# A change to a kernel

A Trainium2 kernel in raw Bass for eight cores. Each change is traced through the code before it is run; then its result is given, and at the end why.

## The inputs

From the reference program:

~~~python
D_MODEL = 2048
BATCH = 1
SEQ = 8192
DEPTH = 1
DEC_BATCH = 32
DEC_SEQ = 4
PAST_LEN = 16384
D_MIX = D_MODEL
D_ATTN = D_MIX // 2
D_CHUNK = D_MIX - D_ATTN
HEAD_DIM = 64
N_HEADS_A = D_ATTN // HEAD_DIM
CHUNK = 128
GROUP_WIDTH_B = 128
N_GROUPS_B = D_CHUNK // GROUP_WIDTH_B
DILATIONS = ((128, 1), (512, 4), (2048, 16))
MAX_WINDOW = 2048
BLOCK = 128
ROPE_THETA = 10000.0
EPS = 1e-6
NEG_INF = -1e30
SPLITS = (D_ATTN, 2 * D_ATTN, 3 * D_ATTN, 4 * D_ATTN, 4 * D_ATTN + D_CHUNK, 4 * D_ATTN + 2 * D_CHUNK)
D_IN = 4 * D_ATTN + 3 * D_CHUNK
def setup_inputs(seed: int = 0) -> dict:
    key = jax.random.key(seed)
    ks = jax.random.split(key, 14)
    wb = min(MAX_WINDOW, PAST_LEN)
    nrm = jax.random.normal
    f32 = jnp.float32
    return {
        'x_prompt': nrm(ks[0], (BATCH, SEQ, D_MODEL), f32),
        'x_sample': nrm(ks[1], (DEC_BATCH, DEC_SEQ, D_MODEL), f32),
        'cache_k': nrm(ks[2], (DEPTH, DEC_BATCH, wb, N_HEADS_A, HEAD_DIM), f32),
        'cache_v': nrm(ks[3], (DEPTH, DEC_BATCH, wb, N_HEADS_A, HEAD_DIM), f32),
        'norm_g': 1.0 + 0.02 * nrm(ks[4], (DEPTH, D_MODEL), f32),
        'w_in': nrm(ks[5], (DEPTH, D_MODEL, D_IN), f32) * D_MODEL ** -0.5,
        'ln_g': 1.0 + 0.02 * nrm(ks[6], (DEPTH, D_CHUNK), f32),
        'ln_b': 0.02 * nrm(ks[7], (DEPTH, D_CHUNK), f32),
        'w_s': nrm(ks[8], (DEPTH, N_GROUPS_B, CHUNK, CHUNK), f32) * CHUNK ** -0.5,
        'b_s': 1.0 + 0.02 * nrm(ks[9], (DEPTH, N_GROUPS_B, CHUNK), f32),
        'w_out': nrm(ks[10], (DEPTH, D_MIX, D_MODEL), f32) * D_MIX ** -0.5,
        'final_g': 1.0 + 0.02 * nrm(ks[11], (D_MODEL,), f32),
    }
~~~

## The kernel

This version passes the check below. Parts that the changes do not touch are left out, as marked.

~~~python
import numpy as np
from contextlib import ExitStack
import concourse.bass as bass
import concourse.mybir as mybir
from concourse.bass_utils import run_bass_kernel_spmd
F32, BF16 = mybir.dt.float32, mybir.dt.bfloat16
AF = mybir.ActivationFunctionType
ALU = mybir.AluOpType
AX = mybir.AxisListType
NCORES = 8
D = 2048
DIN = 7168
TOWN = 1024
THALO = 2048
EPS = 1e-6
SCALE = 0.125
C_Q, C_K, C_V, C_GA, C_U, C_VC, C_GB = 0, 1024, 2048, 3072, 4096, 5120, 6144
def sl(start, n, step):
    return slice(start, start + (n - 1) * step + 1, step)
class Arena:
    def __init__(self, ap, nwords):
        self.ap = ap
        self.n = nwords
        self.p = 0
    def f32(self, n):
        self.p = (self.p + 15) // 16 * 16
        a = self.ap[:, self.p:self.p + n]
        self.p += n
        assert self.p <= self.n, ("arena overflow", self.p, self.n)
        return a
    def bf(self, n):
        assert n % 2 == 0
        return self.f32(n // 2).bitcast(BF16)
def blk_rows(n):
    if n < 24:
        return 128, (n % 8) * 128
    return 16, 1024
PIECES = [C_K, C_K + 512, C_V, C_V + 512, C_VC, C_VC + 512, C_U, C_U + 512, C_Q, C_Q + 512]
SLOT = [1, 2, 0, 3, 1, 2, 0, 1, 2, 0]
SLOT_USE = [SLOT[:p].count(SLOT[p]) for p in range(10)]
PREV_PIECE = [max([q for q in range(p) if SLOT[q] == SLOT[p]], default=None) for p in range(10)]
CBLK = [24] + list(range(16, 24))
TSPLIT = ((0, 352), (352, 344), (696, 344))
def tile_list():
    def nat(n, p):
        return (p, n, blk_rows(n)[1], blk_rows(n)[0])
    out = [nat(n, p) for p in range(4) for n in range(8)]
    out += [nat(n, p) for n in range(8, 20) for p in range(4)]
    out += [nat(n, p) for p in range(4) for n in range(20, 25)]
    out += [nat(n, p) for n in CBLK for p in (4, 5)]
    out += [(p, cb, t0, nt) for p in (6, 7) for cb in range(4) for (t0, nt) in TSPLIT]
    out += [nat(n, p) for p in (8, 9) for n in range(16, 25)]
    return out
TILES = tile_list()
NT = len(TILES)
LAST_OF_P = [max(k for k, t in enumerate(TILES) if t[0] == p) for p in range(10)]
FIRST_OF_P = [min(k for k, t in enumerate(TILES) if t[0] == p) for p in range(10)]
ROPES = [k for k, t in enumerate(TILES) if t[0] in (0, 1, 8, 9)]
ROPE_OF = {k: r for r, k in enumerate(ROPES)}
NKR = sum(1 for k in ROPES if TILES[k][0] < 2)
KVT = [k for k, t in enumerate(TILES) if t[0] < 4]
VSCR = [k for k in KVT if TILES[k][0] >= 2 and TILES[k][1] < 24]
VSCR_OF = {k: i for i, k in enumerate(VSCR)}
OWN = [k for k in KVT if TILES[k][1] >= 16]
OWN_OF = {k: i for i, k in enumerate(OWN)}
OWNK = [k for k in OWN if TILES[k][0] < 2]
OWNV = [k for k in OWN if TILES[k][0] >= 2]
LAST_READ = {n: max(k for k in KVT if TILES[k][1] == n) for n in range(25)}
LAST_ROPE_OF_BLK = {n: max(ROPE_OF[k] for k in KVT if TILES[k][1] == n and TILES[k][0] < 2) for n in range(25)}
MULS = [k for k, t in enumerate(TILES) if t[0] in (6, 7)]
MUL_OF = {k: q for q, k in enumerate(MULS)}
FIRST_MID = next(k for k, t in enumerate(TILES) if t[1] == 8)
GCOLS = [('b', 0), ('b', 1)]
# ... lines 74 to 76 left out
GTILES = [(kind, c, t0, nt) for (kind, c) in GCOLS for (t0, nt) in TSPLIT]
NG = len(GTILES)
GPIECES = [(kind, 2 * q) for q in range(4) for kind in ('b', 'a')]
GPIECE_LAST = [max(g for g, t in enumerate(GTILES) if t[0] == kind and t[1] in (c, c + 1)) for (kind, c) in GPIECES]
def order_p():
    ev = [('W', 0), ('W', 1)]
    st = dict(x=0, s=0, t=0, fr=0)
    def build(n):
        while st['x'] <= min(n + 2, 24):
            ev.append(('X', st['x']))
            st['x'] += 1
            if st['x'] <= 2:
                ev.append(('S', st['s']))
                st['s'] += 1
        while st['s'] <= min(n + 1, 24):
            ev.append(('S', st['s']))
            st['s'] += 1
        ev.append(('T', n))
        st['t'] = n + 1
    roped = []
    muls = []
    for k, (p, b, t0, nt) in enumerate(TILES):
# ... lines 99 to 144 left out
        if k >= FIRST_OF_P[6] + 4 and muls:
            ev.append(('D', muls.pop(0)))
            if len(muls) > 1:
                ev.append(('D', muls.pop(0)))
        if k == FIRST_OF_P[7]:
            ev.append(('TQ', 0))
    while roped:
        ev.append(('F', ROPE_OF[roped.pop(0)]))
    return ev
ORDERP = order_p()
def order_a():
    ss = [(0, 0), (1, 0)]
    for it in range(32):
        ss += [(it, 1), (it, 2), (it, 3), (it, 4)]
        if it % 2 == 1 and it + 3 < 32:
            ss.append((it // 2 + 2, 0))
    chunks = [(g, j) for g in range(NG - 3) for j in range(16)]
    ev, pos, gpos, late, made = [], 2, 0, [], 0
    for u in range(160):
        h, i = u // 20, u % 20
        if h >= 1 and i == 0:
            ev.append(('QZ', h))
        ev.append(('QK', u))
        if made < len(late) and late[made][0] <= u:
            ev.append(('GY', late[made][1]))
            made += 1
        n = len(chunks) * (u + 1) // 160
        while gpos < n:
            g, j = chunks[gpos]
            m = min(n - gpos, 16 - j)
            ev.append(('G', g, j, j + m))
            gpos += m
            if j + m == 16:
                ev.append(('GE', g))
                late.append((u + 1, g))
        if u >= 2:
            ev.append(('PV', u - 2))
        if h >= 1 and i == 1:
            ev.append(('XC', h - 1))
        if h >= 1 and i == 2:
            ev.append(('FIN', h - 1))
        if late and made and not (h >= 1 and i in (1, 2)):
            ev.append(('GM', late.pop(0)[1]))
            made -= 1
        if h >= 1 and i == 4:
            ev.append(('WO', h - 1))
        if u >= 1 and u % 10 != 9 and pos < len(ss):
            ev.append(('SS',) + ss[pos])
            pos += 1
            if pos == len(ss):
                ev.append(('WO', 8))
        if gpos >= 16 * (GPIECE_LAST[5] + 1) and ('WO', 9) not in ev:
            ev.append(('WO', 9))
    ev += [('PV', 158), ('PV', 159), ('XC', 7)]
    ev += [('GY', g) for _, g in late[made:]]
    ev += [('GM', g) for _, g in late]
    for g in range(NG - 3, NG):
        ev += [('G', g, 0, 16), ('GE', g), ('GY', g)]
        if g == NG - 3:
            ev.append(('FIN', 7))
    ev += [('GM', g) for g in range(NG - 3, NG)]
    assert pos == len(ss), (pos, len(ss))
    order = [e[0] + str(e[1]) for e in ev if e[0] in ('GE', 'GY', 'GM')]
    assert all(order.index('GY%d' % g) < order.index('GE%d' % (g + 1)) for g in range(NG - 1))
    return ev
ORDERA = order_a()
def build_program():
    nc = bass.Bass("TRN2", target_bir_lowering=False)
    def din(name, shape, dt=F32):
        return nc.dram_tensor(name, list(shape), dt, kind="ExternalInput").ap()
    def dout(name, shape, dt=F32):
        return nc.dram_tensor(name, list(shape), dt, kind="ExternalOutput").ap()
# ... lines 217 to 242 left out
    kscr = nc.dram_tensor("kscr", [4, 1024, 1024], BF16, kind="Internal").ap()
    cvscr = nc.dram_tensor("cvscr", [4, 1024, 1024], BF16, kind="Internal").ap()
    woscr = nc.dram_tensor("woscr", [D, D], BF16, kind="Internal").ap()
    vscr = nc.dram_tensor("vscr", [3072, 8 * 192], BF16, kind="Internal").ap()
    w_in_v = w_in.rearrange("(j p) c -> p j c", p=128)
    w_out_v = woscr.rearrange("(j p) c -> p j c", p=128)
    NW = 53200
    with ExitStack() as es:
        arena_t = es.enter_context(nc.sbuf_tensor("arena", [128, NW], F32))
        ps = es.enter_context(nc.psum_tensor("ps", [128, 4096], F32))
        psb = ps[:, :].bitcast(BF16)
        def sem(name):
            return es.enter_context(nc.semaphore(name))
        def sems(name, n):
            return [sem("%s%d" % (name, i)) for i in range(n)]
        A = Arena(arena_t, NW)
        ident = A.bf(128)
# ... lines 260 to 263 left out
        KT = A.bf(8 * 3072).rearrange("p (h t) -> p h t", h=8)
# ... lines 265 to 267 left out
        QTA = A.bf(8 * 1040).rearrange("p (h t) -> p h t", h=8)
        CT = A.bf(8 * 1040).rearrange("p (h t) -> p h t", h=8)
# ... lines 270 to 280 left out
        A.p = aq_mark
# ... lines 282 to 286 left out
        A.p = aq_mark
# ... lines 288 to 291 left out
        A.p = s3_mark
# ... lines 293 to 301 left out
        A.p = s3_mark
# ... lines 303 to 308 left out
        A.p = wm_mark
        mtab = A.bf(5 * 512).rearrange("p (m f) -> p m f", m=5)
        masks = A.bf(288).rearrange("p (b m q) -> p b m q", b=4, m=9)
        QsBD = A.bf(4 * 8 * 8).rearrange("p (b h q) -> p b h q", b=4, h=8)
# ... lines 313 to 318 left out
        A.p = ln_mark
        Vt = A.bf(37 * 192).rearrange("p (m c) -> p m c", m=37)
        KTsP = A.bf(8 * 128).rearrange("p (h t) -> p h t", h=8)
        A.p = s3_mark
        PTf = [A.bf(512) for _ in range(3)]
        QZ = A.bf(2 * 1024).rearrange("p (e t) -> p e t", e=2)
        KTc = [A.bf(8 * 128).rearrange("p (m c) -> p m c", m=8) for _ in range(2)]
        rD = A.f32(1024)
        gx = A.f32(352)
        gc = A.f32(352)
        gy = [A.bf(352) for _ in range(3)]
        assert A.p <= wm_mark
        wg_marks = [r_mark + 4096, r_mark + 6144, r_mark + 8192]
        WG = []
        for a in wg_marks:
            A.p = a
            WG.append(A.bf(16 * 256).rearrange("p (j c) -> p j c", j=16))
        Kc, Vc, WoK = [], [], []
        for a in (r_mark + 10240, r_mark + 2048):
            A.p = a
            Kc.append(A.bf(8 * 256).rearrange("p (m c) -> p m c", m=8))
            Vc.append(A.bf(8 * 256).rearrange("p (m c) -> p m c", m=8))
            A.p = a
            WoK += [A.bf(2048), A.bf(2048)]
        A.p = wg_marks[2]
        WoG = [A.bf(2048), A.bf(2048)]
        A.p = r_mark
        XYc = [A.f32(1024) for _ in range(2)]
        A.p = xnT_mark
# ... lines 348 to 350 left out
        A.p = ln_mark
        fgb = A.f32(2048)
        def wo_rows(j):
            if 8 <= j < 15:
                return [KT[:, j - 8, 0:1024], KT[:, j - 8, 1024:2048]]
            if j == 15 or j < 2:
                a = {15: 0, 0: 2, 1: 4}[j]
                return [KT[:, a, 2048:3072], KT[:, a + 1, 2048:3072]]
            r = WoK[j - 2] if j < 6 else WoG[j - 6]
            return [r[:, 0:1024], r[:, 1024:2048]]
        XY = ps[:, 0:2048].rearrange("p (e t) -> p e t", e=2)
        pkt = psb[:, 7 * 1024:7 * 1024 + 512].rearrange("p (m c) -> p m c", m=4)
        pSs = [ps[:, 7 * 512 + 256 + 96 * i:7 * 512 + 256 + 96 * i + 72].rearrange("p (m q) -> p m q", m=9) for i in range(2)]
        pNs = [ps[:, 7 * 512 + 256 + 96 * i + 72:7 * 512 + 256 + 96 * i + 80] for i in range(2)]
        pDs = [ps[:, 7 * 512 + 256 + 96 * i + 80:7 * 512 + 256 + 96 * i + 88] for i in range(2)]
        s_const = sem("const_in")
        s_gbc = sem("gbc_in")
        s_xin = sems("x_in", 2)
# ... lines 369 to 378 left out
        s_nat = sem("nat_full")
# ... lines 380 to 400 left out
        s_vcn = sem("vc_norm_done")
# ... lines 402 to 410 left out
        s_qs = sem("qsbd_done")
        s_vin = sems("v_in", 3)
# ... lines 413 to 426 left out
        s_pt = sem("pt_done")
        s_pv = sem("pv_done")
        s_ln = sem("ln_done")
        s_rd = sem("rd_done")
        s_fm = sem("fin_mul_done")
        s_kc = sems("kc_in", 2)
        s_vc = sems("vc_in", 2)
        s_strs = sem("s_tr_done")
        s_ktc = sem("s_ktc_done")
        s_sqk = sem("s_qk_done")
        s_sexp = sem("s_exp_done")
        s_sm = sem("s_mask_done")
        s_ssum = sem("s_sum_done")
        s_spv = sem("s_pv_done")
        s_srd = sem("s_rd_done")
        s_sos = sem("s_os_done")
        s_sout = sem("s_out_done")
        s_wo = sems("wo_in", 16)
        s_pck = sem("cache_k_cast")
        s_pcv = sem("cache_v_cast")
        s_pcw = sem("w_out_cast")
# ... lines 448 to 457 left out
        def x_src(n):
            if n < 16:
                return x_halo[n * 128:(n + 1) * 128, :]
            return x_own[(n - 16) * 128:(n - 15) * 128, :] if n < 24 else x_samp[:, :]
        def own_src(b):
            return x_own[b * 128:(b + 1) * 128, :] if b < 8 else x_samp[:, :]
        def own_rows(b):
            return 128 if b < 8 else 16
        def nbank(k):
            return ps[:, (4 + k % 2) * 512:(5 + k % 2) * 512]
        def pst_of(n):
            return psb[:, (n % 2) * 2048:(n % 2 + 1) * 2048].rearrange("p (j t) -> p j t", j=16)
        def pk_of(r):
            s = r % 2
            return psb[:, (6 + s) * 1024:(6 + s) * 1024 + 512].rearrange("p (i t) -> p i t", i=4)
        def rope_bufs(r):
            s = r % 2
            return (raw[s], rt[s], rtmp[s], rob[s]) if r < NKR else (rawq[s], rtq[s], rtmpq[s], robq[s])
        def rope_tab(k):
            p, n, t0, nt = TILES[k]
            return tabs[n % 8] if p < 2 else tabq[:, n - 16, :]
        def rope_dst(k):
            p, n, t0, nt = TILES[k]
            h4 = 4 * (p % 2)
            if p >= 8:
                return QTA[:, h4:h4 + 4, t0:t0 + nt]
            if n == 24:
                return KTs[:, h4:h4 + 4, 0:16]
            lt = n * 128 if n < 16 else 2048 + t0
            return KT[:, h4:h4 + 4, lt:lt + 128]
        def mix_ps(pos):
            return ps[:, (pos % 2) * 1024:(pos % 2) * 1024 + 8 * own_rows((pos - 1) % 9)].rearrange("p (g t) -> p g t", g=8)
        def ps_unit(u):
            return ps[:, (4 + u % 2) * 512:(5 + u % 2) * 512]
        def gbank(g):
            return ps[:, 6 * 512:6 * 512 + GTILES[g][3]]
        def gpiece(g):
            kind, c, t0, nt = GTILES[g]
            return GPIECES.index((kind, c // 2 * 2)), 128 * (c % 2)
# ... lines 497 to 523 left out
        def unit_mask(u):
            i = u % 20
            return mtab[:, 0 if i < 4 else 1 if i == 4 else 2 if i < 12 else 3 if i < 16 else 4, :]
        def tensor_program(E):
            E.wait_ge(s_const, 32)
            for ev in ORDERP:
                if ev[0] == 'T':
# ... lines 531 to 537 left out
                    for j in range(16):
                        ins = E.transpose(out=pst[:, j, 0:nt], in_=xn[n % 2][0:nt, j * 128:(j + 1) * 128], identity=ident[0:nt, 0:nt])
                    ins.then_inc(s_tr, 1)
                elif ev[0] == 'N':
                    k = ev[1]
# ... lines 543 to 549 left out
                    W = Wst[SLOT[p]]
                    for j in range(16):
                        if p in (6, 7):
                            ins = E.matmul(out=nbank(k)[:, 0:nt], lhsT=W[:, j, b * 128:(b + 1) * 128], rhs=xnT[:, j, t0:t0 + nt], start=(j == 0), stop=(j == 15))
                        else:
                            ins = E.matmul(out=nbank(k)[0:nt, :], lhsT=xnT[:, j, t0:t0 + nt], rhs=W[:, j, :], start=(j == 0), stop=(j == 15))
                    ins.then_inc(s_nat, 1)
                elif ev[0] == 'F':
                    r = ev[1]
# ... lines 559 to 563 left out
                    for i in range(4):
                        ins = E.transpose(out=pk[:, i, 0:nt], in_=rope_bufs(r)[3][0:nt, i * 128:(i + 1) * 128], identity=ident[0:nt, 0:nt])
                    ins.then_inc(s_ktr, 1)
                elif ev[0] == 'M':
                    pos = ev[1]
# ... lines 569 to 572 left out
                    else:
                        E.wait_ge(s_vcn, pos)
                    E.wait_ge(s_wm, 32)
                    if pos >= 2:
                        E.wait_ge(s_mixd, pos - 1)
                    for g in range(8):
                        if b < 8:
                            ins = E.matmul(out=mix_ps(pos)[:, g, :], lhsT=vcn[:, b, g * 128:(g + 1) * 128], rhs=WmT[:, g, :], start=True, stop=True)
                        else:
                            ins = E.matmul(out=mix_ps(pos)[:, g, :], lhsT=vcn[0:16, 8, g * 128:(g + 1) * 128], rhs=WmS[0:16, g, :], start=True, stop=True)
                    ins.then_inc(s_mix, 1)
            E.wait_ge(s_kt, len(ROPES))
            E.wait_ge(s_natf, NT)
            E.wait_ge(s_vsd2, 2)
            E.wait_ge(s_mixd, 9)
            for ev in ORDERA:
                if ev[0] == 'QK':
# ... lines 590 to 597 left out
                    for kt, qs, c, nq in unit_scores(u):
                        ins = E.matmul(out=ps_unit(u)[:, c:c + 2 * nq].rearrange("p (e q) -> p e q", e=2), lhsT=KT[:, hp, kt], rhs=QZ[:, :, qs], start=True, stop=True)
                    ins.then_inc(s_qk, 1)
                elif ev[0] == 'PV':
                    u = ev[1]
# ... lines 603 to 606 left out
                    if u % 20 == 0:
                        E.wait_ge(s_vin[0], 16 * (hp + 1))
                    if u % 20 == 4:
                        E.wait_ge(s_vin[1], 16 * (hp + 1))
                    if u % 20 == 12:
                        E.wait_ge(s_vin[2], 48 * (hp + 1))
                    E.wait_ge(s_pt, u + 1)
                    for e in range(2):
                        for n, (vt, pc, oc) in enumerate(unit_values(u, e)):
                            ins = E.matmul(out=XY[:, e, oc], lhsT=Vt[:, vt, 64 * e:64 * e + 128], rhs=PTf[u % 3][:, pc], start=(u % 20 == 0 and n < 2), stop=False, skip_group_check=True)
                    ins.then_inc(s_pv, 1)
                elif ev[0] == 'G':
                    g, j0, j1 = ev[1], ev[2], ev[3]
                    kind, c, t0, nt = GTILES[g]
                    w, cs = gpiece(g)
                    if j0 == 0:
                        E.wait_ge(s_wg[w % 3], 16 * (w // 3 + 1))
                        if g >= 1:
                            E.wait_ge(s_gx, g)
                    for j in range(j0, j1):
                        ins = E.matmul(out=gbank(g), lhsT=WG[w % 3][:, j, cs:cs + 128], rhs=xnT[:, j, t0:t0 + nt], start=(j == 0), stop=(j == 15))
                    if j1 == 16:
                        ins.then_inc(s_g, 1)
                elif ev[0] == 'SS' and ev[2] in (1, 2):
                    it, half = ev[1], ev[2] - 1
                    qi, sub = it // 2, it % 2
                    E.wait_ge(s_kc[qi % 2], 16 * (qi // 2 + 1))
                    if half:
                        E.wait_ge(s_ktc, 2 * it + 1)
                    elif it >= 1:
                        E.wait_ge(s_sos, it)
                    for m in range(4):
                        ins = E.transpose(out=pkt[:, m, :], in_=Kc[qi % 2][:, 4 * half + m, 128 * sub:128 * sub + 128], identity=ident)
                    ins.then_inc(s_strs, 1)
                elif ev[0] == 'SS' and ev[2] == 3:
                    it = ev[1]
                    b, hp = it // 2 % 4, it // 8 * 2 + it % 2
                    s = it % 2
                    E.wait_ge(s_ktc, 2 * it + 2)
                    E.wait_ge(s_qs, 10)
                    if it >= 2:
                        E.wait_ge(s_sexp, it - 1)
                    for m in range(8):
                        E.matmul(out=pSs[s][:, m, :], lhsT=KTc[s][:, m, :], rhs=QsBD[:, b, hp, :], start=True, stop=True)
                    E.matmul(out=pSs[s][:, 8, :], lhsT=KTsP[:, hp, :], rhs=QsBD[:, b, hp, :], start=True, stop=True).then_inc(s_sqk, 1)
                elif ev[0] == 'SS' and ev[2] == 4:
                    it = ev[1]
                    b, hp = it // 2 % 4, it // 8 * 2 + it % 2
                    qi, sub, s = it // 2, it % 2, it % 2
                    E.wait_ge(s_sm, it + 1)
                    E.wait_ge(s_vc[qi % 2], 16 * (qi // 2 + 1))
                    if it >= 2:
                        E.wait_ge(s_sos, it - 1)
                    for m in range(8):
                        E.matmul(out=pNs[s], lhsT=Vc[qi % 2][:, m, 128 * sub:128 * sub + 128], rhs=PTs[s][:, m, :], start=(m == 0), stop=False)
                    E.matmul(out=pNs[s], lhsT=Vs[0:16, hp * 128:hp * 128 + 128], rhs=PTs[s][0:16, 8, :], start=False, stop=True)
                    E.wait_ge(s_ssum, it + 1)
                    E.matmul(out=pDs[s], lhsT=onesf, rhs=PTsum[s][:, 0:8], start=True, stop=True).then_inc(s_spv, 1)
            for b in range(9):
                nt = own_rows(b)
# ... lines 667 to 669 left out
                if b == 1:
                    E.wait_ge(s_exp, 160)
                    E.wait_ge(s_gx, NG)
                    E.wait_ge(s_sos, 32)
                if b >= 2:
                    E.wait_ge(s_yf, b - 1)
# ... lines 676 to 679 left out
                for n, (q, j) in enumerate(parts):
                    if b == 0 and q == 0:
# ... lines 682 to 684 left out
                        if j == 0:
                            E.wait_ge(s_fm, 32)
                        E.wait_ge(s_wo[j], 32 if j in (15, 0, 1) else 16)
                    lh = QTA[:, j, b * 128:b * 128 + nt] if j < 8 else CT[:, j - 8, b * 128:b * 128 + nt]
                    rh = wo_rows(j)[q // 2][:, (q % 2) * 512:(q % 2 + 1) * 512]
                    ins = E.matmul(out=po[0:nt, q * 512:(q + 1) * 512], lhsT=lh, rhs=rh, start=(j == 8), stop=(j == 7))
                ins.then_inc(s_po, 1)
        def scalar_program(E):
            for ev in ORDERP:
# ... lines 694 to 703 left out
                elif ev[0] == 'T':
# ... lines 705 to 707 left out
                    if 8 <= n < 24:
                        E.wait_ge(s_nat, LAST_READ[n - 8] + 1)
                    E.activation(out=xnT[:, 0:8, tok0:tok0 + nt], in_=pst_of(n)[:, 0:8, 0:nt], func=AF.Copy).then_inc(s_xa, 1)
                elif ev[0] == 'F':
# ... lines 712 to 714 left out
                    if r == NKR:
                        E.wait_ge(s_vcn, 8)
                        E.wait_ge(s_vcs, 16)
                    E.activation(out=rope_dst(ROPES[r]), in_=pk_of(r)[:, :, 0:nt], func=AF.Copy).then_inc(s_kt, 1)
                elif ev[0] == 'E':
                    k = ev[1]
                    p, n, t0, nt = TILES[k]
                    cc = 512 * (p % 2)
                    E.wait_ge(s_nat, k + 1)
                    if k in ROPE_OF:
                        r = ROPE_OF[k]
# ... lines 726 to 777 left out
            for ev in ORDERA:
                if ev[0] == 'QK':
                    u = ev[1]
                    if u == 0:
                        E.wait_ge(s_ktr, len(ROPES))
                    E.wait_ge(s_qk, u + 1)
                    if u >= 3:
                        E.wait_ge(s_pv, u - 2)
                    E.activation(out=PTf[u % 3], in_=ps_unit(u), func=AF.Exp, scale=SCALE).then_inc(s_exp, 1)
                elif ev[0] == 'XC':
                    hp = ev[1]
                    E.wait_ge(s_pv, 20 * (hp + 1))
                    if hp >= 1:
                        E.wait_ge(s_fm, 4 * hp)
# ... lines 792 to 814 left out
                elif ev[0] == 'SS' and ev[2] == 3:
                    it = ev[1]
                    s = it % 2
                    E.wait_ge(s_sqk, it + 1)
                    if it >= 2:
                        E.wait_ge(s_spv, it - 1)
                    E.activation(out=PTs[s], in_=pSs[s], func=AF.Exp, scale=SCALE).then_inc(s_sexp, 1)
            for b in range(9):
                nt = own_rows(b)
# ... lines 824 to 829 left out
        def vector_program(E):
            E.wait_ge(s_gbc, 16)
            for ev in ORDERP:
# ... lines 833 to 843 left out
                elif ev[0] == 'T':
# ... lines 845 to 847 left out
                    if 8 <= n < 24:
                        E.wait_ge(s_nat, LAST_READ[n - 8] + 1)
                    E.tensor_copy(out=xnT[:, 8:16, tok0:tok0 + nt], in_=pst_of(n)[:, 8:16, 0:nt]).then_inc(s_xb, 1)
                elif ev[0] == 'E' and ev[1] in ROPE_OF:
# ... lines 852 to 858 left out
                    SN = tb[0:nt, 64:96].unsqueeze(1).to_broadcast([nt, 8, 32])
                    SP = tb[0:nt, 96:128].unsqueeze(1).to_broadcast([nt, 8, 32])
# ... lines 861 to 865 left out
                    if r >= 2:
                        E.wait_ge(s_rob, r - 1)
                        ok = [o for o in OWNK if ROPE_OF[o] <= r - 2]
                        if ok:
                            E.wait_ge(s_rof, len(ok))
                    E.tensor_tensor(out=tm4[0:nt, :, 0, :], in0=rw4[0:nt, :, 1, :], in1=SN, op=ALU.mult).then_inc(s_rtmp, 1)
                    E.tensor_tensor(out=tm4[0:nt, :, 1, :], in0=rw4[0:nt, :, 0, :], in1=SP, op=ALU.mult).then_inc(s_rtmp, 1)
# ... lines 873 to 877 left out
                elif ev[0] == 'E' and TILES[ev[1]][0] == 5:
# ... lines 879 to 895 left out
                    if pos >= 3:
                        E.wait_ge(s_vcn, pos - 2)
                    if pos == 2:
                        E.wait_ge(s_vns, 1)
# ... lines 900 to 914 left out
                elif ev[0] == 'M':
# ... lines 916 to 919 left out
                    if pos == 0:
                        E.wait_ge(s_kt, NKR)
                        E.wait_ge(s_rof, len(OWNK))
                    if b < 8:
                        E.tensor_tensor(out=CT[:, :, b * 128:(b + 1) * 128], in0=mix_ps(pos), in1=bsb, op=ALU.add).then_inc(s_mixd, 1)
# ... lines 925 to 927 left out
                elif ev[0] == 'D':
# ... lines 929 to 935 left out
                    E.tensor_tensor(out=c, in0=c, in1=sil[q % 5][:, 0:nt], op=ALU.mult).then_inc(s_tm, 1)
            E.memset(QsBD.rearrange("p b h q -> p (b h q)"), 0.0).then_inc(s_qs, 1)
            E.wait_ge(s_kt, len(ROPES))
            E.memset(QZ[64:128, 0], 0.0).then_inc(s_qz, 1)
            E.memset(QZ[0:64, 1], 0.0).then_inc(s_qz, 1)
            for h in range(2):
                E.tensor_copy(out=QZ[64 * h:64 * h + 64, h], in_=QTA[64 * h:64 * h + 64, 0, 0:1024]).then_inc(s_qzc, 1)
            E.memset(KTsP.rearrange("p h t -> p (h t)"), 0.0).then_inc(s_qs, 1)
            E.wait_ge(s_qs, 2)
            for b in range(4):
                E.tensor_copy(out=QsBD[0:64, b, :, 0:4], in_=QTA[0:64, :, 1024 + 4 * b:1028 + 4 * b]).then_inc(s_qs, 1)
                E.tensor_copy(out=QsBD[64:128, b, :, 4:8], in_=QTA[64:128, :, 1024 + 4 * b:1028 + 4 * b]).then_inc(s_qs, 1)
            E.tensor_copy(out=KTsP[:, :, 0:16], in_=KTs).then_inc(s_qs, 1)
            E.wait_ge(s_mkin, 16)
            E.wait_ge(s_mtin, 16)
            for ev in ORDERA:
# ... lines 952 to 956 left out
                elif ev[0] == 'XC':
                    hp = ev[1]
                    E.wait_ge(s_pv, 20 * (hp + 1))
                    if hp >= 1:
                        E.wait_ge(s_fm, 4 * hp)
# ... lines 962 to 980 left out
                elif ev[0] == 'GM':
# ... lines 982 to 985 left out
                    if kind == 'b':
                        a = CT[:, c, t0:t0 + nt]
                        E.tensor_tensor(out=a, in0=a, in1=y, op=ALU.mult).then_inc(s_gm, 1)
                    else:
                        E.wait_ge(s_fm, 4 * (c + 1))
                        nq = min(nt, 1024 - t0)
                        if nq < nt:
                            E.tensor_copy(out=SGs[:, c, :], in_=y[:, nq:nt]).then_inc(s_sgs, 1)
                        a = QTA[:, c, t0:t0 + nq]
                        E.tensor_tensor(out=a, in0=a, in1=y[:, 0:nq], op=ALU.mult).then_inc(s_gm, 1)
                elif ev[0] == 'SS' and ev[2] in (1, 2):
                    it, half = ev[1], ev[2] - 1
                    E.wait_ge(s_strs, 2 * it + half + 1)
                    if it >= 2:
                        E.wait_ge(s_sqk, it - 1)
                    E.tensor_copy(out=KTc[it % 2][:, 4 * half:4 * half + 4, :], in_=pkt).then_inc(s_ktc, 1)
                elif ev[0] == 'SS' and ev[2] == 3:
                    it = ev[1]
                    b, s = it // 2 % 4, it % 2
                    E.wait_ge(s_sexp, it + 1)
                    E.tensor_tensor(out=PTs[s], in0=PTs[s], in1=masks[:, b], op=ALU.mult).then_inc(s_sm, 1)
                    E.wait_ge(s_sm, it + 1)
                    E.tensor_reduce(out=PTsum[s][:, 0:8], in_=PTs[s].rearrange("p m q -> p q m"), axis=AX.X, op=ALU.add).then_inc(s_ssum, 1)
                elif ev[0] == 'SS' and ev[2] == 4:
                    it = ev[1]
                    s = it % 2
# ... lines 1012 to 1014 left out
                    if it >= 2:
                        E.wait_ge(s_sout, 2 * (it - 1))
                    E.tensor_tensor(out=os_[s][:, 0:8], in0=pNs[s], in1=rDs[s][:, 0:8], op=ALU.mult).then_inc(s_sos, 1)
            E.wait_ge(s_sgs, 8)
            E.wait_ge(s_sout, 64)
# ... lines 1020 to 1036 left out
                E.scalar_tensor_tensor(out=yf[s][0:nt, :], in0=yf[s][0:nt, :], scalar=sm[0:nt, c + 3:c + 4], in1=fgb[0:nt, :],
                                       op0=ALU.mult, op1=ALU.mult).then_inc(s_yn, 1)
        def load_gate(E, w):
            kind, c = GPIECES[w]
            c0 = (C_GB if kind == 'b' else C_GA) + 128 * c
            E.dma_start(out=WG[w % 3], in_=w_in_v[:, :, c0:c0 + 256]).then_inc(s_wg[w % 3], 16)
        def load_cache(E, qi, src, dst, sg):
            s = qi % 2
            b, qd = qi % 4, qi // 4
            cs = slice(256 * qd, 256 * qd + 256)
            E.dma_start(out=dst[s], in_=src[b, :, cs].rearrange("(r i) c -> i r c", r=8)).then_inc(sg[s], 16)
        def cast_cache(E, src, dst, b, sg):
            E.dma_start(out=dst[b, 0:512, :].rearrange("(r i) c -> r i c", r=4), in_=src[b, 1536:2048, :].rearrange("(i r) c -> r i c", r=4)).then_inc(sg, 16)
            E.dma_start(out=dst[b, 512:1024, :].rearrange("(r i) c -> r i c", r=4), in_=src[b].rearrange("(i r) c -> r i c", r=16)[0:4]).then_inc(sg, 16)
        def gpsimd_program(E):
            E.dma_start(out=ident, in_=ident_d).then_inc(s_const, 16)
            E.dma_start(out=onesf, in_=ones_d).then_inc(s_const, 16)
            for q in range(2):
                E.memset(vbf[q][:, :, 1, :], 1.0).then_inc(s_v1, 1)
            for ev in ORDERP:
                if ev[0] == 'W':
# ... lines 1058 to 1060 left out
                    if p >= 4:
                        E.wait_ge(s_nat, LAST_OF_P[PREV_PIECE[p]] + 1)
                    E.dma_start(out=Wst[SLOT[p]], in_=w_in_v[:, :, PIECES[p]:PIECES[p] + 512]).then_inc(s_win[SLOT[p]], 16)
                elif ev[0] == 'E' and ev[1] in ROPE_OF:
# ... lines 1065 to 1068 left out
                    C = rope_tab(k)[0:nt, 0:64].unsqueeze(1).to_broadcast([nt, 8, 64])
# ... lines 1070 to 1093 left out
                elif ev[0] == 'PG':
                    if ev[1] == 0:
                        E.wait_ge(s_mixd, 9)
                        E.wait_ge(s_tm, len(MULS))
                        E.dma_start(out=mtab.rearrange("p m f -> p (m f)"), in_=mtab_d).then_inc(s_mtin, 16)
                        E.dma_start(out=masks.rearrange("p b m q -> p (b m q)"), in_=masks_d).then_inc(s_mkin, 16)
                        E.wait_ge(s_nat, LAST_OF_P[7] + 1)
                        for w in range(2):
                            load_gate(E, w)
                    elif ev[1] == 1:
                        E.wait_ge(s_nat, LAST_OF_P[8] + 1)
                        E.wait_ge(s_pck, 128)
                        load_cache(E, 0, kscr, Kc, s_kc)
                        E.wait_ge(s_pcv, 128)
                        load_cache(E, 0, cvscr, Vc, s_vc)
                        load_gate(E, 2)
                    else:
                        E.wait_ge(s_nat, NT)
                        load_cache(E, 1, kscr, Kc, s_kc)
                        load_cache(E, 1, cvscr, Vc, s_vc)
                elif ev[0] == 'CI':
                    E.wait_ge(s_xfree, 1)
                    E.dma_start(out=WmT.rearrange("p g t -> p (g t)"), in_=wsT).then_inc(s_wm, 16)
                    E.dma_start(out=WmS[0:16].rearrange("p g t -> p (g t)"), in_=wsS).then_inc(s_wm, 16)
                elif ev[0] == 'R':
                    pos = ev[1]
# ... lines 1120 to 1122 left out
                    if pos == 0:
                        E.tensor_tensor(out=vco[0][0:16, :], in0=vco[0][0:16, :], in1=lnb[0:16, :], op=ALU.add).then_inc(s_vsf, 1)
                    else:
                        if pos == 1:
                            E.wait_ge(s_nat, LAST_OF_P[3] + 1)
                        E.tensor_tensor(out=vcn[:, b, :], in0=vco[pos % 2], in1=lnb, op=ALU.add).then_inc(s_vcn, 1)
            E.wait_ge(s_pcw, 64)
            for ev in ORDERA:
                if ev[0] == 'SS' and ev[2] == 0:
                    qi = ev[1]
                    E.wait_ge(s_strs, 4 * (qi - 1))
                    load_cache(E, qi, kscr, Kc, s_kc)
                    E.wait_ge(s_spv, 2 * (qi - 1))
                    load_cache(E, qi, cvscr, Vc, s_vc)
                elif ev[0] == 'SS' and ev[2] == 4:
                    it = ev[1]
                    b, hp, s = it // 2 % 4, it // 8 * 2 + it % 2, it % 2
                    E.wait_ge(s_sos, it + 1)
                    for e in range(2):
                        a = QTA[64 * e:64 * e + 64, hp, 1024 + 4 * b:1028 + 4 * b]
                        E.tensor_copy(out=a, in_=os_[s][64 * e:64 * e + 64, 4 * e:4 * e + 4]).then_inc(s_sout, 1)
                elif ev[0] == 'FIN':
                    hp = ev[1]
                    E.wait_ge(s_rd, hp + 1)
                    for e in range(2):
                        npp = slice(64 * e, 64 * e + 64)
                        for par in range(2):
                            cs = slice(512 * par, 512 * par + 512)
                            E.tensor_tensor(out=QTA[npp, hp, sl(par, 512, 2)], in0=XYc[e][npp, cs], in1=rD[npp, cs], op=ALU.mult).then_inc(s_fm, 1)
                elif ev[0] == 'GE':
                    for w in range(3, 8):
# ... lines 1154 to 1156 left out
                elif ev[0] == 'WO':
                    if ev[1] < 7:
                        E.wait_ge(s_qk, 20 * (ev[1] + 1))
                    elif ev[1] == 8:
                        E.wait_ge(s_spv, 32)
                    else:
                        E.wait_ge(s_g, GPIECE_LAST[5] + 1)
                    for j in {0: (8,), 1: (9, 15), 2: (10,), 3: (11, 0), 4: (12,), 5: (13, 1), 6: (14,), 8: (2, 3, 4, 5), 9: (6, 7)}[ev[1]]:
                        halves = wo_rows(j)
                        if j in (15, 0, 1):
                            for q in range(2):
                                E.dma_start(out=halves[q], in_=w_out_v[:, j, 1024 * q:1024 * q + 1024]).then_inc(s_wo[j], 16)
                        else:
                            whole = KT[:, j - 8, 0:2048] if j >= 8 else WoK[j - 2] if j < 6 else WoG[j - 6]
                            E.dma_start(out=whole, in_=w_out_v[:, j, :]).then_inc(s_wo[j], 16)
        def sync_program(E):
            E.dma_start(out=gbc, in_=norm_g.partition_broadcast(128)).then_inc(s_gbc, 16)
            for ev in ORDERP:
                if ev[0] == 'X':
                    n = ev[1]
                    nt = blk_rows(n)[0]
                    if n == 2:
# ... lines 1179 to 1185 left out
                elif ev[0] == 'E':
# ... lines 1187 to 1189 left out
                    if k in VSCR_OF:
                        v = VSCR_OF[k]
                        E.wait_ge(s_vbf, v + 1)
                        E.dma_start(out=vscr[n * 128:n * 128 + 128, (p % 2) * 768:(p % 2) * 768 + 768], in_=vbf[v % 2].rearrange("p h a c -> p (h a c)")).then_inc(s_vs[v % 2], 16)
                    if k in OWN_OF:
                        o = OWN_OF[k]
# ... lines 1196 to 1198 left out
                        else:
                            dst = v_own[t0:t0 + 128, cc:cc + 512] if n < 24 else v_samp[:, cc:cc + 512]
                            E.wait_ge(s_vf, OWNV.index(k) + 1)
                        E.dma_start(out=dst, in_=of[o % 3][0:nt, :]).then_inc(s_of[o % 3], 16)
                elif ev[0] == 'CI':
                    E.wait_ge(s_kt, NKR)
# ... lines 1205 to 1211 left out
                    E.dma_start(out=bsb.rearrange("p g t -> p (g t)"), in_=b_s.partition_broadcast(128)).then_inc(s_cin, 16)
                    E.wait_ge(s_vsf, 1)
                    E.dma_start(out=vc_samp[:, :], in_=vco[0][0:16, :]).then_inc(s_vcs, 16)
                elif ev[0] == 'TQ':
                    E.wait_ge(s_mix, 9)
                    E.dma_start(out=tabq.rearrange("p b f -> p (b f)"), in_=tab_d[:, 16 * 128:25 * 128]).then_inc(s_tq, 16)
            for hp in range(8):
                if hp == 0:
                    E.wait_ge(s_vcn, 8)
                else:
                    E.wait_ge(s_pv, 20 * hp - 16)
                cs = slice(hp * 192, hp * 192 + 192)
                E.dma_start(out=Vt[:, 0:16, :], in_=vscr[0:2048, cs].rearrange("(k r) c -> k r c", r=16)).then_inc(s_vin[0], 16)
                if hp >= 1:
                    E.wait_ge(s_pv, 20 * hp - 8)
                E.dma_start(out=Vt[:, 16:25, :], in_=vscr[1920:3072, cs].rearrange("(m p) c -> p m c", p=128)).then_inc(s_vin[1], 16)
                if hp >= 1:
                    E.wait_ge(s_pv, 20 * hp)
                for m in range(3):
                    E.dma_start(out=Vt[:, 25 + 4 * m:29 + 4 * m, :], in_=vscr[1536 + 512 * m:2048 + 512 * m, cs].rearrange("(k r) c -> k r c", r=4)).then_inc(s_vin[2], 16)
            E.wait_ge(s_pv, 160)
            E.dma_start(out=fgb, in_=final_g.partition_broadcast(128)).then_inc(s_fg, 16)
            E.wait_ge(s_g, NG)
            for b in range(11):
                if b < 9:
                    nt = own_rows(b)
# ... lines 1238 to 1241 left out
                if b >= 2:
# ... lines 1243 to 1245 left out
                    E.wait_ge(s_yn, o + 1)
                    E.dma_start(out=dst, in_=yf[o % 2][0:nt, :]).then_inc(s_yo[o % 2], 16)
            E.wait_ge(s_yo[0], 16 * 5)
            E.wait_ge(s_yo[1], 16 * 4)
        block = es.enter_context(nc.Block())
        @block.tensor
        def _(E):
            tensor_program(E)
        @block.scalar
        def _(E):
            scalar_program(E)
        @block.vector
        def _(E):
            vector_program(E)
        @block.gpsimd
        def _(E):
            gpsimd_program(E)
        @block.sync
        def _(E):
            sync_program(E)
    return nc
def _host_constants(c):
    half = 32
# ... lines 1269 to 1279 left out
        cs, sn = np.cos(ang).astype(np.float32), np.sin(ang).astype(np.float32)
# ... lines 1281 to 1297 left out
    ident = np.eye(128, dtype=np.float32)
# ... lines 1299 to 1312 left out
_CACHE = {}
def kernel(x_prompt, x_sample, cache_k, cache_v, norm_g, w_in, ln_g, ln_b, w_s, b_s, w_out, final_g):
# ... lines 1315 to 1328 left out
    ident, ones, masks = _static_constants()
# ... lines 1330 to 1357 left out
    R = res.results
# ... lines 1359 to 1368 left out
~~~

## The check

Each version is built for the chip and then run in the instruction-level simulator with its race detector on. The run must end, and the outputs must be finite and agree with the reference within bounds. A version can fail by a data race, a semaphore race, a deadlock, NaN or inf, wrong values, a read of memory that it has not written, or a refusal by the build. The simulator fills memory that was never written with NaN and refuses most reads of bytes that still belong to an earlier tile. The race detector takes semaphore waits and drains, with what follows from them, as order. Queue order serves between TensorE's matmuls and transposes, except in the row-tile case below; on another engine it does not order a compute instruction's write after an earlier compute instruction's read, whatever the distance. It also counts as data races, when nothing orders them, two engines on one PSUM bank and 32-partition quadrant, reads included; two matmuls from different row tiles of one tiling mode into one bank and quadrant; and two Pool instructions in which different Q7 cores both read or both write the same 16 partitions, the cores being counted from each operand's start partition. A wait on an engine's compute instruction covers its earlier compute instructions. Most reads of SBUF or PSUM bytes last written under another tensor's name are refused, padding included.

## Change 1, to the kernel above

~~~diff
--- before.py
+++ after.py
@@ -155,7 +155,7 @@
 def order_a():
     ss = [(0, 0), (1, 0)]
     for it in range(32):
-        ss += [(it, 1), (it, 2), (it, 3), (it, 4)]
+        ss += [(it, 3), (it, 4)]
         if it % 2 == 1 and it + 3 < 32:
             ss.append((it // 2 + 2, 0))
     chunks = [(g, j) for g in range(NG - 3) for j in range(16)]
@@ -188,7 +188,7 @@
             made -= 1
         if h >= 1 and i == 4:
             ev.append(('WO', h - 1))
-        if u >= 1 and u % 10 != 9 and pos < len(ss):
+        if u >= 1 and u % 2 == 1 and pos < len(ss):
             ev.append(('SS',) + ss[pos])
             pos += 1
             if pos == len(ss):
@@ -322,7 +322,6 @@
         A.p = s3_mark
         PTf = [A.bf(512) for _ in range(3)]
         QZ = A.bf(2 * 1024).rearrange("p (e t) -> p e t", e=2)
-        KTc = [A.bf(8 * 128).rearrange("p (m c) -> p m c", m=8) for _ in range(2)]
         rD = A.f32(1024)
         gx = A.f32(352)
         gc = A.f32(352)
@@ -336,7 +335,7 @@
         Kc, Vc, WoK = [], [], []
         for a in (r_mark + 10240, r_mark + 2048):
             A.p = a
-            Kc.append(A.bf(8 * 256).rearrange("p (m c) -> p m c", m=8))
+            Kc.append(A.bf(2 * 1024).rearrange("p (s t) -> p s t", s=2))
             Vc.append(A.bf(8 * 256).rearrange("p (m c) -> p m c", m=8))
             A.p = a
             WoK += [A.bf(2048), A.bf(2048)]
@@ -359,7 +358,6 @@
             r = WoK[j - 2] if j < 6 else WoG[j - 6]
             return [r[:, 0:1024], r[:, 1024:2048]]
         XY = ps[:, 0:2048].rearrange("p (e t) -> p e t", e=2)
-        pkt = psb[:, 7 * 1024:7 * 1024 + 512].rearrange("p (m c) -> p m c", m=4)
         pSs = [ps[:, 7 * 512 + 256 + 96 * i:7 * 512 + 256 + 96 * i + 72].rearrange("p (m q) -> p m q", m=9) for i in range(2)]
         pNs = [ps[:, 7 * 512 + 256 + 96 * i + 72:7 * 512 + 256 + 96 * i + 80] for i in range(2)]
         pDs = [ps[:, 7 * 512 + 256 + 96 * i + 80:7 * 512 + 256 + 96 * i + 88] for i in range(2)]
@@ -431,8 +429,6 @@
         s_fm = sem("fin_mul_done")
         s_kc = sems("kc_in", 2)
         s_vc = sems("vc_in", 2)
-        s_strs = sem("s_tr_done")
-        s_ktc = sem("s_ktc_done")
         s_sqk = sem("s_qk_done")
         s_sexp = sem("s_exp_done")
         s_sm = sem("s_mask_done")
@@ -627,27 +623,16 @@
                         ins = E.matmul(out=gbank(g), lhsT=WG[w % 3][:, j, cs:cs + 128], rhs=xnT[:, j, t0:t0 + nt], start=(j == 0), stop=(j == 15))
                     if j1 == 16:
                         ins.then_inc(s_g, 1)
-                elif ev[0] == 'SS' and ev[2] in (1, 2):
-                    it, half = ev[1], ev[2] - 1
-                    qi, sub = it // 2, it % 2
-                    E.wait_ge(s_kc[qi % 2], 16 * (qi // 2 + 1))
-                    if half:
-                        E.wait_ge(s_ktc, 2 * it + 1)
-                    elif it >= 1:
-                        E.wait_ge(s_sos, it)
-                    for m in range(4):
-                        ins = E.transpose(out=pkt[:, m, :], in_=Kc[qi % 2][:, 4 * half + m, 128 * sub:128 * sub + 128], identity=ident)
-                    ins.then_inc(s_strs, 1)
                 elif ev[0] == 'SS' and ev[2] == 3:
                     it = ev[1]
                     b, hp = it // 2 % 4, it // 8 * 2 + it % 2
                     s = it % 2
-                    E.wait_ge(s_ktc, 2 * it + 2)
+                    E.wait_ge(s_kc[it // 2 % 2], 16 * (it // 4 + 1))
                     E.wait_ge(s_qs, 10)
-                    if it >= 2:
-                        E.wait_ge(s_sexp, it - 1)
+                    if it >= 1:
+                        E.wait_ge(s_sos, it)
                     for m in range(8):
-                        E.matmul(out=pSs[s][:, m, :], lhsT=KTc[s][:, m, :], rhs=QsBD[:, b, hp, :], start=True, stop=True)
+                        E.matmul(out=pSs[s][:, m, :], lhsT=Kc[it // 2 % 2][:, it % 2, 128 * m:128 * m + 128], rhs=QsBD[:, b, hp, :], start=True, stop=True)
                     E.matmul(out=pSs[s][:, 8, :], lhsT=KTsP[:, hp, :], rhs=QsBD[:, b, hp, :], start=True, stop=True).then_inc(s_sqk, 1)
                 elif ev[0] == 'SS' and ev[2] == 4:
                     it = ev[1]
@@ -993,12 +978,6 @@
                             E.tensor_copy(out=SGs[:, c, :], in_=y[:, nq:nt]).then_inc(s_sgs, 1)
                         a = QTA[:, c, t0:t0 + nq]
                         E.tensor_tensor(out=a, in0=a, in1=y[:, 0:nq], op=ALU.mult).then_inc(s_gm, 1)
-                elif ev[0] == 'SS' and ev[2] in (1, 2):
-                    it, half = ev[1], ev[2] - 1
-                    E.wait_ge(s_strs, 2 * it + half + 1)
-                    if it >= 2:
-                        E.wait_ge(s_sqk, it - 1)
-                    E.tensor_copy(out=KTc[it % 2][:, 4 * half:4 * half + 4, :], in_=pkt).then_inc(s_ktc, 1)
                 elif ev[0] == 'SS' and ev[2] == 3:
                     it = ev[1]
                     b, s = it // 2 % 4, it % 2
@@ -1040,11 +1019,12 @@
             kind, c = GPIECES[w]
             c0 = (C_GB if kind == 'b' else C_GA) + 128 * c
             E.dma_start(out=WG[w % 3], in_=w_in_v[:, :, c0:c0 + 256]).then_inc(s_wg[w % 3], 16)
-        def load_cache(E, qi, src, dst, sg):
-            s = qi % 2
-            b, qd = qi % 4, qi // 4
-            cs = slice(256 * qd, 256 * qd + 256)
-            E.dma_start(out=dst[s], in_=src[b, :, cs].rearrange("(r i) c -> i r c", r=8)).then_inc(sg[s], 16)
+        def load_cache_v(E, qi):
+            cs = slice(256 * (qi // 4), 256 * (qi // 4) + 256)
+            E.dma_start(out=Vc[qi % 2], in_=cvscr[qi % 4, :, cs].rearrange("(r i) c -> i r c", r=8)).then_inc(s_vc[qi % 2], 16)
+        def load_cache_kt(E, qi):
+            cs = slice(256 * (qi // 4), 256 * (qi // 4) + 256)
+            E.dma_start_transpose(out=Kc[qi % 2], in_=kscr[qi % 4, :, cs]).then_inc(s_kc[qi % 2], 16)
         def cast_cache(E, src, dst, b, sg):
             E.dma_start(out=dst[b, 0:512, :].rearrange("(r i) c -> r i c", r=4), in_=src[b, 1536:2048, :].rearrange("(i r) c -> r i c", r=4)).then_inc(sg, 16)
             E.dma_start(out=dst[b, 512:1024, :].rearrange("(r i) c -> r i c", r=4), in_=src[b].rearrange("(i r) c -> r i c", r=16)[0:4]).then_inc(sg, 16)
@@ -1102,15 +1082,12 @@
                             load_gate(E, w)
                     elif ev[1] == 1:
                         E.wait_ge(s_nat, LAST_OF_P[8] + 1)
-                        E.wait_ge(s_pck, 128)
-                        load_cache(E, 0, kscr, Kc, s_kc)
                         E.wait_ge(s_pcv, 128)
-                        load_cache(E, 0, cvscr, Vc, s_vc)
+                        load_cache_v(E, 0)
                         load_gate(E, 2)
                     else:
                         E.wait_ge(s_nat, NT)
-                        load_cache(E, 1, kscr, Kc, s_kc)
-                        load_cache(E, 1, cvscr, Vc, s_vc)
+                        load_cache_v(E, 1)
                 elif ev[0] == 'CI':
                     E.wait_ge(s_xfree, 1)
                     E.dma_start(out=WmT.rearrange("p g t -> p (g t)"), in_=wsT).then_inc(s_wm, 16)
@@ -1130,10 +1107,8 @@
             for ev in ORDERA:
                 if ev[0] == 'SS' and ev[2] == 0:
                     qi = ev[1]
-                    E.wait_ge(s_strs, 4 * (qi - 1))
-                    load_cache(E, qi, kscr, Kc, s_kc)
                     E.wait_ge(s_spv, 2 * (qi - 1))
-                    load_cache(E, qi, cvscr, Vc, s_vc)
+                    load_cache_v(E, qi)
                 elif ev[0] == 'SS' and ev[2] == 4:
                     it = ev[1]
                     b, hp, s = it // 2 % 4, it // 8 * 2 + it % 2, it % 2
@@ -1169,6 +1144,15 @@
                         else:
                             whole = KT[:, j - 8, 0:2048] if j >= 8 else WoK[j - 2] if j < 6 else WoG[j - 6]
                             E.dma_start(out=whole, in_=w_out_v[:, j, :]).then_inc(s_wo[j], 16)
+        def load_v(E, hp, part):
+            cs = slice(hp * 192, hp * 192 + 192)
+            if part == 0:
+                E.dma_start(out=Vt[:, 0:16, :], in_=vscr[0:2048, cs].rearrange("(k r) c -> k r c", r=16)).then_inc(s_vin[0], 16)
+            elif part == 1:
+                E.dma_start(out=Vt[:, 16:25, :], in_=vscr[1920:3072, cs].rearrange("(m p) c -> p m c", p=128)).then_inc(s_vin[1], 16)
+            else:
+                for m in range(3):
+                    E.dma_start(out=Vt[:, 25 + 4 * m:29 + 4 * m, :], in_=vscr[1536 + 512 * m:2048 + 512 * m, cs].rearrange("(k r) c -> k r c", r=4)).then_inc(s_vin[2], 16)
         def sync_program(E):
             E.dma_start(out=gbc, in_=norm_g.partition_broadcast(128)).then_inc(s_gbc, 16)
             for ev in ORDERP:
@@ -1215,20 +1199,21 @@
                 elif ev[0] == 'TQ':
                     E.wait_ge(s_mix, 9)
                     E.dma_start(out=tabq.rearrange("p b f -> p (b f)"), in_=tab_d[:, 16 * 128:25 * 128]).then_inc(s_tq, 16)
-            for hp in range(8):
-                if hp == 0:
-                    E.wait_ge(s_vcn, 8)
-                else:
-                    E.wait_ge(s_pv, 20 * hp - 16)
-                cs = slice(hp * 192, hp * 192 + 192)
-                E.dma_start(out=Vt[:, 0:16, :], in_=vscr[0:2048, cs].rearrange("(k r) c -> k r c", r=16)).then_inc(s_vin[0], 16)
-                if hp >= 1:
-                    E.wait_ge(s_pv, 20 * hp - 8)
-                E.dma_start(out=Vt[:, 16:25, :], in_=vscr[1920:3072, cs].rearrange("(m p) c -> p m c", p=128)).then_inc(s_vin[1], 16)
-                if hp >= 1:
-                    E.wait_ge(s_pv, 20 * hp)
-                for m in range(3):
-                    E.dma_start(out=Vt[:, 25 + 4 * m:29 + 4 * m, :], in_=vscr[1536 + 512 * m:2048 + 512 * m, cs].rearrange("(k r) c -> k r c", r=4)).then_inc(s_vin[2], 16)
+            E.wait_ge(s_vcn, 8)
+            for part in range(3):
+                load_v(E, 0, part)
+            E.wait_ge(s_pck, 128)
+            E.wait_ge(s_nat, LAST_OF_P[8] + 1)
+            load_cache_kt(E, 0)
+            E.wait_ge(s_nat, NT)
+            load_cache_kt(E, 1)
+            for ev in ORDERA:
+                if ev[0] == 'PV' and ev[1] < 140 and ev[1] % 20 in (3, 11, 19):
+                    E.wait_ge(s_pv, ev[1] + 1)
+                    load_v(E, ev[1] // 20 + 1, ev[1] % 20 // 8)
+                elif ev[0] == 'SS' and ev[2] == 0:
+                    E.wait_ge(s_sqk, 2 * (ev[1] - 1))
+                    load_cache_kt(E, ev[1])
             E.wait_ge(s_pv, 160)
             E.dma_start(out=fgb, in_=final_g.partition_broadcast(128)).then_inc(s_fg, 16)
             E.wait_ge(s_g, NG)
~~~

### Trace

1. Hunks in order.
 a. `order_a`: each `it` gives two events, `(it, 3), (it, 4)`, not four.
 b. SS pacing changes from `u % 10 != 9` to `u % 2 == 1`.
 c. `KTc` is removed after `s3_mark`; `rD`, `gx`, `gc`, `gy` move down.
 d. `Kc` becomes `[128, 2, 1024]` bf16.
 e. `pkt`, the lower half of bank 7, is removed.
 f. `s_strs` and `s_ktc` are removed.
 g. TensorE: the transposes go, and SS 3 reads `Kc` under new waits.
 h. VectorE: the `pkt` copies go.
 i. `load_cache` splits into `load_cache_v` and `load_cache_kt`, a DMA transpose.
 j. Pool issues only V loads, and its `s_pck` wait goes.
 k. `load_v` is a helper; the SP tail now walks `ORDERA` for Vt and Kc loads.

2. Event count. `ss` holds 2 initial loads, 64 compute events, and a load after each odd `it` with `it + 3 < 32`. Those are it = 1, 3, ..., 27, so 14. The total is 80. `pos` starts at 2, so 78 are needed. Odd `u` from 1 to 159 offers 80. Event 78 falls at u = 155, where `WO 8` is appended, and `assert pos == len(ss)` holds. The G, GE, GY and GM placement does not use `pos`, so its order assert is unaffected.

3. Does the new K layout match V and the masks? The old load took row `128*r + i` to `Kc[i, r, c]`, and the transpose put channel on partition and i on the free axis for m = r. The new source is `kscr[qi % 4, :, cs]`, shape [1024, 256]; transposed it is [256, 1024], or two 128-channel blocks, matching out [128, 2, 1024] with channel `128*s + p`. The matmul reads `[:, it % 2, 128*m:128*m+128]`, which is rows 128m to 128m+127 of channel block `it % 2`. V takes columns `128*sub` of the same block with the same `m`. The mapping agrees if the builder blocks a wide transpose as `(s p)`; the printed text does not show that method's rule for a three-dimensional output.

4. Is the DMA transpose legal? It is issued from `sync_program`, so from SP. The Trainium skill's DMA page asks for HWDGE, an SBUF destination, a 2-byte dtype, a partition count in multiples of 16 and 32-byte alignment. The source is bf16 in DRAM, 1024 rows are a multiple of 16, and the arena rounds each start to 16 words, 64 bytes, while the offsets 10240 and 2048 keep that if `r_mark` is aligned. There is no cast: `kscr` and `Kc` are both BF16. The destination has partition only in dim 0.

5. The same page warns that two transposing streams corrupt each other. All ten-odd calls to `load_cache_kt` come from SP alone, so there is one stream; the count is 2 + 14 = 16. No other printed DMA transposes. Scalar lines are partly left out, but the diff adds none there.

6. Who writes `kscr` before the first transpose? The casts raise `s_pck`, four batches times two DMAs times 16, which is 128. SP executes `E.wait_ge(s_pck, 128)` before `load_cache_kt(E, 0)`. The wait lost from Pool therefore reappears on the engine that now reads. Later loads follow it on SP.

7. First use of Kc's bytes. `Kc[0]` is at `r_mark + 10240`. 2*1024 bf16 is 1024 words, the same size as 8*256, so `Vc` stays put. The gate placement (pieces of slot 1 at 4096, slot 2 at 8192) puts Kc[0] in weight slot 2, used last by piece 8; the Wst lines are left out. SP waits `s_nat >= LAST_OF_P[8] + 1`, the same count the Pool load used. `Kc[1]` at `r_mark + 2048` waits `s_nat >= NT`. Pool formerly also had `s_mixd` and `s_tm` behind it. Does that matter? Weight slot 2 took piece 8 through a DMA that TensorE itself waited for, so its readers are the matmuls counted by `s_nat`. Closed for what is printed.

8. Reuse of a Kc slot. For qi = 2, SP waits `s_sqk >= 2`: it = 0 and 1 have read slot 0. For qi = 3 the wait is 4, covering it = 2, 3 on slot 1. For qi = 15 it is 28, covering it = 26, 27, that is qi = 13. The last SS 3 matmul carries the increment, and matmuls complete in program order, so earlier reads are covered.

9. Full waits. `s_kc[it // 2 % 2]` must reach `16 * (it // 4 + 1)`: it = 0 gives 16 on slot 0; it = 4 (qi = 2) gives 32; it = 31 (qi = 15) gives 128 on slot 1, its eighth load. Each next load of a slot is issued only after readers that waited for the previous full count, so two DMAs never fill one count together.

10. Bank 7. SS 3 of `it` writes bank 7 after `s_sos >= it`, the last VectorE read of `it - 1`. ScalarE reads scores after `s_sqk >= it + 1`. SS 4 writes `pNs` after `s_sm >= it + 1`, which follows that exp. VectorE then reads and raises `s_sos`. At it = 0 the earlier reader is ScalarE in `pk_of`; TensorE has waited `s_kt >= len(ROPES)`. The old `s_sexp >= it - 1` is implied by the stronger wait. No two engines meet in the bank.

11. Accumulation bits. `start=True` in SS 3 clears the whole bank's bits. The `pNs` group opens and closes inside SS 4, with only `pNs` matmuls between its start and stop, then `pDs`. No group is open at a clear.

12. `PTs` and `PTsum` reuse: the exp at `it` waits `s_spv >= it - 1`, and VectorE follows via `s_sexp`; unchanged. Removing VectorE's copies removes no wait another printed consumer relied on, since `s_sqk >= it - 1` guarded only `KTc`.

13. Moved scratch. `KTc` was two times 512 words, 1024, exactly `rD`'s size; `gx`, `gc`, `gy` move into old `rD` bytes. `rD` is written on the XC path after `s_pv >= 20`, and the G results follow `s_g`. TensorE starts both only after `s_kt`, `s_natf`, `s_vsd2` and `s_mixd` complete. Previous occupants are in left-out lines, but these waits cover that phase's tensor, transpose and mix work. The arena shrinks, so `A.p <= wm_mark` holds.

14. Vt loads on SP. Part 0 for hp = 1 comes at PV 3 with `s_pv >= 4`; formerly `20*1 - 16 = 4`. PV 11 gives 12, PV 19 gives 20, as before. `ev[1] % 20 // 8` is 0, 1, 2. The last is PV 139, for hp = 7. Head 0 loads all three parts after `s_vcn`, unchanged.

15. Can SP's merged order deadlock? Each SP wait names a PV or SS 3 earlier in `ORDERA`; part 2 for head 1, issued at PV 19, is needed only at PV 32, and load qi is listed before `(2*qi, 3)`. TensorE's `s_sos >= it` waits for VectorE's earlier SS 4. Everything needed sits earlier in one shared order, so there is no cycle. Before that order, `s_pck` and `s_nat` depend on work that needs no later SP issue in the printed lines.

16. `WO 8` overwrites Kc and Vc after `s_spv >= 32`, when all 32 score and value passes, hence all transposes, are finished. Closed.

17. No fault was found. The riskiest new access is the SP transpose into `Kc`; `E.wait_ge(s_sqk, 2 * (ev[1] - 1))` closes its reuse, and `s_kc` its reads. The remaining doubt is the builder's handling of the 256-column transpose. The forecast is a pass.

Verdict before the run: it passes the check (chance of passing: 77 in 100).

### Result

The version failed with a data race.

~~~text
RaceCondition: Single-core race (core 0)
READ(arena) without proper synchronization with prior op WRITE(arena) which is DVE instruction #415, but this READ is only synchronized with DVE instructions through #414.
Prior Instruction I-10915 : DVE TensorCopy out=[dt.bfloat16@arena_set+105248:[[106400, 128], [128, 8], [1, 16]]] in=[dt.bfloat16@arena_set+512:[[106400, 128], [1, 128]]]  update:S[qsbd_done]++1
Current Instruction I-4133 :  PE Matmult out=[dt.float32@ps_set+3904:[[4096, 128], [1, 8]]] in=[dt.bfloat16@arena_set+97184:[[106400, 128], [1, 8]], dt.bfloat16@arena_set+105248:[[106400, 128], [1, 128]]] start_tensor_calc=True stop_tensor_calc=True tile_size=(128, 128) tile_position=(0, 0)  update:S[s_qk_done]++1
~~~

## Trying a fix

The message names VectorE's `tensor_copy` into `KTsP[:, :, 0:16]` (#415) as the write and TensorE's ninth SS 3 matmul, `lhsT=KTsP[:, hp, :]`, as the read; TensorE is ordered only through #414. The `s_qs` increments are one for the `QsBD` memset, one for the `KTsP` memset, eight for the `QsBD` copies, and the eleventh for that copy. `E.wait_ge(s_qs, 10)` stops one short. Before the change, `E.wait_ge(s_ktc, 2 * it + 2)` hid this, because the `KTc` copies follow #415 on VectorE. The change replaced that wait with `s_kc`; `s_sos >= it` is absent at it = 0 and covers #415 only later. Trace step 12 overlooked this ordering. The repair must cover the eleventh increment, and the existing wait is the smallest place. No other printed `s_qs` consumer has a short count.

~~~diff
--- before.py
+++ after.py
@@ -629,5 +629,5 @@
                     s = it % 2
                     E.wait_ge(s_kc[it // 2 % 2], 16 * (it // 4 + 1))
-                    E.wait_ge(s_qs, 10)
+                    E.wait_ge(s_qs, 11)
                     if it >= 1:
                         E.wait_ge(s_sos, it)
~~~

Count 11 is reached by the `KTsP` copy itself, so the first SS 3 read follows #415 and all earlier `QsBD` writes. VectorE issues that copy before walking `ORDERA` and needs no SS result for it, so no wait cycle appears. No space changes. The remaining risks are a later fault that this early stop hid: the layout of the wide transpose into `Kc`, or earlier occupants of the moved scratch. They keep the forecast short of certain. Chance of passing: 77 in 100.

The patched version passed the check.

The run confirms that count 11 closes the reported race. It also bears out, in the simulator, the wide transpose and the moved scratch that the forecast doubted; the patched version was not run on a chip. The patch cures the fault: TensorE waits for the one `KTsP` copy it reads, and no part of the change is given up.

## Why change 1 failed

A wait for at least a count covers a producer only if the count cannot be reached before the increment of that producer, or of something ordered after it. The passing kernel already had 10 here; the `s_ktc` wait protected the read only because, by the check's rule, a wait on an engine's compute instruction covers its earlier compute instructions. A chip could be harmed too (not run): the Trainium skill's architecture page says the engines synchronize only through semaphores, so the matmul could read zeros left by the memset in place of the new keys.

The trace in hindsight. Step 12 went wrong: "Removing VectorE's copies removes no wait another printed consumer relied on, since `s_sqk >= it - 1` guarded only `KTc`". It looked at the wait inside VectorE's removed block and not at the one removed from TensorE. Step 9 checked the new `s_kc` wait for `Kc` but never the `lhsT` of the last matmul. No step counted `s_qs`, though its wait stands unchanged between the edited lines. The replacement `s_kc` comes from a DMA on SP and says nothing of VectorE's `KTsP` copy. The first SS event comes at `u` = 1, before `PV` 0, so no `s_pt` wait of a `PV` event comes in front of it.

Step 13's "`gx`, `gc`, `gy` move into old `rD` bytes" is not exact: they take 352 + 352 + 3 * 176 = 1232 words against the 1024 of `rD`, so the end of `gy[1]` and all of `gy[2]` lie in old `gx` bytes. The reported race does not turn on that, and the patched version passed with this layout.

To carry over. When a change removes a wait on another engine's semaphore, list every buffer that engine wrote or read before the awaited instruction, and recount the increments of the waits that remain against each operand, on the first trip above all.
